# A change to a kernel

A Trainium2 kernel in raw Bass for eight cores. Each change is traced through the code before it is run; then its result is given, and at the end why.

## The inputs

From the reference program:

~~~python
D_MODEL = 1024
BATCH = 8
SEQ = 2048
DEPTH = 1
GRID_W = 64
MIX_WIDTH = D_MODEL
FOURIER_WIDTH = MIX_WIDTH // 2
N_FOURIER_GROUPS = 4
FG_DIM = FOURIER_WIDTH // N_FOURIER_GROUPS
NA_WIDTH = MIX_WIDTH - FOURIER_WIDTH
HEAD_DIM = 64
NA_HEADS = NA_WIDTH // HEAD_DIM
WIN_R_MAX = 8
WIN_C = 16
IN_COLS = FOURIER_WIDTH + 3 * NA_WIDTH
D_FF = 2816
CONV_W = 3
N_MOD = 6
EPS = 1e-6
NEG_INF = -1e30
kernel_name = "hybrid_fourier_natten_convffn_adaln"
def setup_inputs(seed: int = 0) -> dict:
    key = jax.random.key(seed)
    ks = jax.random.split(key, 20)
    L, D = DEPTH, D_MODEL
    nrm = jax.random.normal
    return {
        "x": nrm(ks[0], (BATCH, SEQ, D), jnp.float32),
        "c": nrm(ks[1], (BATCH, D), jnp.float32),
        "w_ada": nrm(ks[2], (L, D, N_MOD * D), jnp.float32) * (0.5 * D ** -0.5),
        "b_ada": nrm(ks[3], (L, N_MOD * D), jnp.float32) * 0.02,
        "g_mix": 1.0 + 0.02 * nrm(ks[4], (L, D), jnp.float32),
        "w_in": nrm(ks[5], (L, D, IN_COLS), jnp.float32) * D ** -0.5,
        "w_four": nrm(ks[6], (L, N_FOURIER_GROUPS, FG_DIM, FG_DIM), jnp.float32) * FG_DIM ** -0.5,
        "rpb": nrm(ks[7], (L, NA_HEADS, 2 * WIN_R_MAX - 1, 2 * WIN_C - 1), jnp.float32) * 0.1,
        "g_four_out": 1.0 + 0.02 * nrm(ks[8], (L, FOURIER_WIDTH), jnp.float32),
        "g_na_out": 1.0 + 0.02 * nrm(ks[9], (L, NA_WIDTH), jnp.float32),
        "w_out": nrm(ks[10], (L, MIX_WIDTH, D), jnp.float32) * MIX_WIDTH ** -0.5,
        "g_ffn": 1.0 + 0.02 * nrm(ks[11], (L, D), jnp.float32),
        "w_up": nrm(ks[12], (L, D, 2 * D_FF), jnp.float32) * D ** -0.5,
        "conv_w": nrm(ks[13], (L, CONV_W, 2 * D_FF), jnp.float32) * CONV_W ** -0.5,
        "conv_b": nrm(ks[14], (L, 2 * D_FF), jnp.float32) * 0.02,
        "w_down": nrm(ks[15], (L, D_FF, D), jnp.float32) * D_FF ** -0.5,
        "g_final": 1.0 + 0.02 * nrm(ks[16], (D,), jnp.float32),
    }
~~~

## The kernel

This version passes the check below. Parts that the changes do not touch are left out, as marked.

~~~python
import math
from contextlib import ExitStack
import numpy as np
import ml_dtypes
import concourse.bass as bass
import concourse.mybir as mybir
from concourse.bass_utils import run_bass_kernel_spmd
F32 = mybir.dt.float32
BF16 = mybir.dt.bfloat16
AF = mybir.ActivationFunctionType
ALU = mybir.AluOpType
D = 1024
S = 2048
NT = 16
DFF = 2816
NFC = 22
EPS = 1e-6
ENGS = ("pe", "act", "dve", "pool", "sp")
TAIL = {"pe": 150.0, "act": 180.0, "dve": 150.0, "pool": 200.0, "sp": 50.0}
DMA_RATE = 270.0
DMA_LAT = 2300.0
DMA_ISSUE = {"sp": 450.0, "pool": 650.0, "act": 450.0}
DMA_FLIGHT = 2600000
class Bank:
    __slots__ = ("n", "pool", "phys", "left", "ops", "done_at", "members", "after")
    def __init__(self, n, pool):
        self.n = n
        self.pool = pool
        self.phys = None
        self.left = 0
        self.ops = []
        self.members = []
        self.after = ()
        self.done_at = 0.0
# ... lines 35 to 37 left out
class Prog:
    G = 64
    def __init__(self, small_end):
        self.ops = []
        self.w = {}
        self.r = {}
        self.base = {}
        self.small_end = small_end
        self.cls = 0.0
        self.dma_last = {}
        self.tag = ""
# ... lines 49 to 85 left out
    def add(self, engs, fn, dur, reads=(), writes=(), banks=(), keys_r=(), keys_w=(), dma=None, nbytes=0, prio=None, tag=None):
        op = Op()
        op.idx = len(self.ops)
        op.engs = (engs,) if isinstance(engs, str) else tuple(engs)
        op.fn = fn
        op.dur = dur
        op.prio = (self.cls if prio is None else prio, op.idx)
        op.preds = {}
        op.succs = []
        op.banks = []
        op.dma = dma
        op.nbytes = nbytes
        op.signal = False
        op.start = None
        op.tag = tag or self.tag
        rset, wset = set(), set()
        for a in reads:
            rset |= self.reg(a)
        for a in writes:
            wset |= self.reg(a)
        rset |= set(("k", k) for k in keys_r)
        wset |= set(("k", k) for k in keys_w)
        def dep(d, raw):
            if d is None or d is op:
                return
            op.preds[d] = op.preds.get(d, False) or raw
        for g in rset:
            dep(self.w.get(g), True)
        for g in wset:
            dep(self.w.get(g), False)
            for d in self.r.get(g, ()):
                dep(d, False)
        for b, i in banks:
            if b not in op.banks:
                op.banks.append(b)
                b.left += 1
                b.members.append(op)
            for q in (range(b.n) if i is None else ((i,) if isinstance(i, int) else i)):
                g = ("b", id(b), q)
                dep(self.w.get(g), True)
                self.w[g] = op
        for g in rset:
            self.r.setdefault(g, set()).add(op)
        for g in wset:
            self.w[g] = op
            self.r[g] = set()
        if dma is not None:
            dep(self.dma_last.get(dma), True)
            self.dma_last[dma] = op
        self.ops.append(op)
        return op
# ... lines 137 to 150 left out
        def gate(op):
            t = op.nbytes
            for d in reversed(flight):
                t += d.nbytes
                if t > DMA_FLIGHT:
                    return d
            return None
        def push(op):
            for e in op.engs:
                cand[e].append(op)
# ... lines 161 to 269 left out
    def emit(self, nc, final_groups):
# ... lines 271 to 313 left out
        with ExitStack() as st:
            esem = {e: st.enter_context(nc.semaphore("s_" + e)) for e in ENGS}
            dsem = {g: st.enter_context(nc.semaphore("d_" + g)) for g in cnt}
# ... lines 317 to 341 left out
            def _(eng):
                run("pe", eng)
            @block.scalar
            def _(eng):
                run("act", eng)
            @block.vector
            def _(eng):
                run("dve", eng)
            @block.gpsimd
            def _(eng):
                run("pool", eng)
            @block.sync
            def _(eng):
                run("sp", eng)
def mm_ns(n, m=128):
    return max(n / 2.4 + 2.5, 56.0 if m > 64 else 30.0)
def act_ns(n, psum, ptr=0, accum=False):
    return n / 1.2 + (50 if psum else 93) + 93 * ptr + (93 if accum else 0)
def dve_ns(n, mode=1.0, ptr=0):
    return n / (0.96 * mode) + 65 + 61 * ptr
def _rs(r):
    return min(max(r - 4, 0), 24)
U_SLOTS = (1, 2, -2, 3, 4, 5, 6, 7)
# ... lines 365 to 367 left out
    kc = p % 64
# ... lines 369 to 405 left out
_CONST = None
def _layout_inputs(inp):
    global _CONST
    if _CONST is None:
        _CONST = _host_constants()
    f32 = np.float32
    def bc(v):
        return np.ascontiguousarray(np.broadcast_to(np.asarray(v, f32)[None, :], (128, v.shape[0])))
    def col(v, nch):
        return np.asarray(v, f32).reshape(nch, 128).T
# ... lines 416 to 425 left out
    w_in = np.asarray(inp["w_in"][0], f32)
    wi = np.zeros((16, 128, 1024), f32)
    cols = [1024 + 128 * j for j in range(4)] + [512 + 128 * j for j in range(4)] + [128 * j for j in range(4)]
    for j, c0 in enumerate(cols):
# ... lines 430 to 433 left out
    colp = np.concatenate(
        [col(b_ada[1024 * b:1024 * (b + 1)], 8) for b in (1, 0, 4, 3)]
        + [col(inp["g_mix"][0], 8), col(inp["g_ffn"][0], 8), col(inp["g_four_out"][0], 4), col(inp["g_na_out"][0], 4),
           np.asarray(inp["conv_w"][0], f32).reshape(3, 44, 128).transpose(2, 0, 1).reshape(128, 132),
           col(inp["conv_b"][0], 44)], axis=1)
# ... lines 439 to 459 left out
def build_nc():
    nc = bass.Bass("TRN2", target_bir_lowering=False)
    def din(name, shape, dt=F32):
        return nc.dram_tensor(name, shape, dt, kind="ExternalInput").ap()
    x = din("x", [S, D])
    ccol = din("ccol", [128, 8])
    w_ada = din("w_ada", [6, 4, 128, 8, 256])
# ... lines 467 to 469 left out
    w_in = din("w_in", [16, 128, 1024])
# ... lines 471 to 474 left out
    colp_d = din("colp", [128, 232])
# ... lines 476 to 478 left out
    y_out = nc.dram_tensor("y", [S, D], F32, kind="ExternalOutput").ap()
    x2_d = nc.dram_tensor("x2s", [S, D], F32, kind="Internal").ap()
    K = 1024
    BASE = nc.sbuf_base + (-nc.sbuf_base) % 64
    P = Prog(BASE + 3200)
    st = ExitStack()
    def T(name, off, shape, dt):
        n = int(np.prod(shape[1:])) * (2 if dt == BF16 else 4)
        assert BASE + off + n <= 229368, (name, off, n)
        t = nc.alloc_sbuf_tensor_at(name, list(shape), dt, offset=BASE + off)
        P.base[t.name] = BASE + off
        return t[:]
    with st:
        ps = st.enter_context(nc.psum_tensor("ps", [128, 8, 512], F32))
        pos = [0]
        def small(name, shape, dt):
            n = int(np.prod(shape[1:])) * (2 if dt == BF16 else 4)
            t = T(name, pos[0], shape, dt)
            pos[0] += n + (-n) % 32
            return t
        ctab = small("ctab_s", [128, 514], BF16)
        colp = small("colp_s", [128, 232], F32)
# ... lines 501 to 503 left out
        epsb = small("epsb", [128, 1], F32)
        G1 = small("G1", [128, 8], F32)
        G2 = small("G2", [128, 8], F32)
        sh1 = small("sh1", [128, 8], BF16)
        sh2 = small("sh2", [128, 8], F32)
        bcol = small("bcol", [128, 12], F32)
        ss = small("ss", [128, 5, 16], F32)
        rstd = small("rstd", [128, 5, 16], F32)
        rden = small("rden", [128, 4, 4], F32)
        ue5 = small("ue5", [128, 4], BF16)
# ... lines 514 to 521 left out
        gmix = colp[:, 32:40]
# ... lines 523 to 527 left out
        win = T("win", R0, [128, 12, 8, 128], BF16)
        winv = T("winv", R0 + 24 * K, [128, 8, 512], BF16)
        hT2 = T("hT2", R0, [128, 8, S], BF16)
        ftab = T("ftab_s", R0, [128, 4, 4, 512], BF16)
        PQ = T("PQ", R0 + 16 * K, [128, 4, 4, 512], BF16)
        R1 = R0 + 32 * K
        hT = [T(f"hT{i}", R1 + i * 8 * K, [128, 8, 512], BF16) for i in range(2)]
        ue = T("ue", R1, [128, 4, 1024], BF16)
        fy = [T(f"fy{i}", R1 + o * K, [128, 512], F32) for i, o in enumerate((12, 14, 0, 2))]
        yfb = [T(f"yfb{i}", R1 + 4 * K + i * K, [128, 512], BF16) for i in range(4)]
# ... lines 538 to 540 left out
        R2 = R1 + 16 * K
        pT = [T(f"pT{i}", R2 + i * 2 * K, [128, 2, 4, 128], BF16) for i in range(3)]
        pX = [T(f"pX{i}", R2 + 6 * K + i * 2 * K, [128, 2, 4, 2, 64], BF16) for i in range(2)]
        peX = [T(f"peX{i}", R2 + 10 * K + i * K, [128, 512], BF16) for i in range(2)]
        NWUP = 6
        wup = [T(f"wup{i}", R2 + i * 2 * K, [128, 8, 128], BF16) for i in range(NWUP)]
        raw = [T(f"raw{i}", R2 + 12 * K + i * 2 * K, [128, 1024], BF16) for i in range(2)]
        gt1 = T("gt1", R2 + 12 * K, [128, D], F32)
        sgm = T("sgm", R2 + 12 * K, [128, S], BF16)
        R3 = R2 + 16 * K
        U = T("U", R3, [128, 4, 2, 8, 128], BF16)
        UX = T("UX", R3 + 16 * K, [128, 512], BF16)
        Q0 = R3 + 17 * K
        mst = [T(f"mst{i}", o_, [128, 8, 256], F32) for i, o_ in enumerate((R3, R3 + 8 * K, Q0 + 32 * K, Q0 + 40 * K))]
        qT = T("qT", Q0, [128, NT, 4, 128], BF16)
        yna = T("yna", Q0, [128, NT, 4, 128], BF16)
        kT = T("kT", Q0 + 32 * K, [128, 4, S], BF16)
        Vx = T("Vx", Q0 + 48 * K, [128, NT, 8, 65], BF16)
# ... lines 559 to 563 left out
        R4 = R3 + 88 * K
        assert O0 + 6 * K <= R4
        uT = T("uT", R4, [128, 4, S], BF16)
        yfT = T("yfT", R4, [128, 4, S], BF16)
        wd = T("wd", R4, [128, NFC, D], BF16)
        NSTG = 4
        stg = [T(f"stg{i}", R4 + 16 * K + i * 4 * K, [128, 1024], F32) for i in range(NSTG)]
        stb = [T(f"stb{i}", R4 + 16 * K + i * 4 * K, [128, 8, 256], BF16) for i in range(NSTG)]
        xs = [T(f"xs{i}", R4 + 32 * K + i * 4 * K, [128, D], F32) for i in range(3)]
        wo = T("wo", R4 + 16 * K, [128, 8, 1024], BF16)
        NXR = 7
        xr = [T(f"xr{i}", (R1 if i < 4 else R4 + 16 * K) + i * 4 * K, [128, D], F32) for i in range(NXR)]
        gt2 = T("gt2", R4 + 44 * K, [128, D], F32)
        bv = T("bv", R4 + 44 * K, [128, 512], F32)
        xn = [T(f"xn{i}", R4 + 48 * K + i * 2 * K, [128, D], BF16) for i in range(2)]
        gfin = T("gfin_s", R4 + 48 * K, [128, D], F32)
        AB = T("AB", R4 + 48 * K, [128, 2, 4, 128], BF16)
        wf = T("wf", R4 + 50 * K, [128, 4, 128], BF16)
        p512 = T("p512", R4 + 51 * K, [128, 512], BF16)
        NXD = 4
# ... lines 584 to 586 left out
        SB_ = [0, 2]
        FB_ = [4, 5, 6, 7]
        MB_ = [0, 4]
        DB_ = [0, 1, 2, 3, 4, 5, 6, 7]
        def V(b, i, lo, hi, p0=0, p1=128):
            return ps[p0:p1, b.phys + i, lo:hi]
        def Vb(b, i=0):
            return ps[:, b.phys + i, :].bitcast(BF16)
        def dma(q, out, in_, sem, nbytes, reads=(), writes=(), keys_r=(), keys_w=(), tag="dma", prio=None):
            sem = sem + ("w" if q == "pool" else "")
            P.add(q, lambda e: e.dma_start(out=out, in_=in_), 0, reads=reads, writes=writes, keys_r=keys_r, keys_w=keys_w,
                  dma=sem, nbytes=nbytes, prio=prio, tag=tag)
        def load(q, out, in_, sem, nbytes, tag="load", **kw):
            dma(q, out, in_, sem, nbytes, writes=[out], tag=tag, **kw)
        def mms(banks, items, tag, dur=None, extra_r=()):
            rd = []
            t = 0.0
            for of, l, r, s0, s1 in items:
                rd += [l, r]
                n = int(np.prod([d[1] for d in list(r.ap)[1:]]))
                m = int(np.prod([d[1] for d in list(l.ap)[1:]]))
                t += mm_ns(n, m)
            def fn(e):
                return [e.matmul(of(), lhsT=l, rhs=r, start=s0, stop=s1) for of, l, r, s0, s1 in items]
            return P.add("pe", fn, dur or t, reads=rd, banks=banks, tag=tag)
        def trs(banks, items, tag):
            def fn(e):
                return [e.transpose(out=of(), in_=i, identity=ident) for of, i in items]
            return P.add("pe", fn, 60.0 * len(items), reads=[i for _, i in items] + [ident], banks=banks, tag=tag)
        def nfree(ap):
            return int(np.prod([d[1] for d in list(ap.ap)[1:]]))
        def ACT(out, in_, func, n, scale=None, bias=None, accum=None, banks=(), reads=None, writes=None, tag="act", psum_out=False):
            kw = {}
            ptr = 0
            rd = [] if callable(in_) else [in_]
            wr = [out]
            for nm, v in (("scale", scale), ("bias", bias)):
                if v is not None:
                    kw[nm] = v
                    if not isinstance(v, float):
                        rd.append(v)
                        ptr += 1
            if accum is not None:
                kw["accum_out"] = accum
                wr.append(accum)
            return P.add("act", lambda e: e.activation(out=out, in_=(in_() if callable(in_) else in_), func=func, **kw),
                         act_ns(n, callable(in_), ptr, accum is not None), reads=rd, writes=wr, banks=banks, tag=tag)
        def TT(eng, out, in0, in1, op, n, mode=1.0, banks=(), tag="tt"):
            rd = [a for a in (in0, in1) if not callable(a)]
            d = dve_ns(n, mode) if eng == "dve" else n * 2.2 / 1.2 + 100
            return P.add(eng, lambda e: e.tensor_tensor(out=out, in0=in0() if callable(in0) else in0,
                                                        in1=in1() if callable(in1) else in1, op=op),
                         d, reads=rd, writes=[out], banks=banks, tag=tag)
        def STT(out, in0, s, in1, op0, op1, n, banks=(), tag="stt"):
            rd = [a for a in (in0, in1) if not callable(a)] + ([] if isinstance(s, float) else [s])
            return P.add("dve", lambda e: e.scalar_tensor_tensor(out=out, in0=in0() if callable(in0) else in0, scalar=s,
                                                                 in1=in1() if callable(in1) else in1, op0=op0, op1=op1),
                         dve_ns(n, 1.0, 0 if isinstance(s, float) else 1), reads=rd, writes=[out], banks=banks, tag=tag)
        def TS(out, in0, s1, op0, n, mode=1.0, s2=None, op1=None, banks=(), tag="ts"):
            rd = ([] if callable(in0) else [in0]) + [s for s in (s1, s2) if s is not None and not isinstance(s, float) and not callable(s)]
            def fn(e):
                kw = dict(scalar1=s1() if callable(s1) else s1, scalar2=s2, op0=op0)
                if op1 is not None:
                    kw["op1"] = op1
                return e.tensor_scalar(out=out, in0=in0() if callable(in0) else in0, **kw)
            return P.add("dve", fn, dve_ns(n, mode, sum(not isinstance(v, float) for v in (s1, s2) if v is not None)), reads=rd, writes=[out],
                         banks=banks, tag=tag)
        def EVAC(out, in_, n, banks, mode=1.0, scale=None, bias=None, tag="evac", engs=("act", "dve")):
            rd = [s for s in (scale, bias) if s is not None and not isinstance(s, float)]
            ptr = len(rd)
            picked = {}
            def fn(e):
                src = in_()
                if op.eng == "act":
                    if scale is None and bias is None:
                        return e.activation(out=out, in_=src, func=AF.Copy)
                    kw = {}
                    if scale is not None:
                        kw["scale"] = scale
                    if bias is not None:
                        kw["bias"] = bias
                    return e.activation(out=out, in_=src, func=AF.Identity, **kw)
                if scale is None and bias is None:
                    return e.tensor_copy(out=out, in_=src)
                if scale is None:
                    return e.tensor_scalar(out=out, in0=src, scalar1=bias, scalar2=None, op0=ALU.add)
                return e.tensor_scalar(out=out, in0=src, scalar1=scale, scalar2=bias, op0=ALU.mult, op1=ALU.add)
            op = P.add(engs, fn, {"act": act_ns(n, True, ptr), "dve": dve_ns(n, mode, ptr)}, reads=rd, writes=[out], banks=banks, tag=tag)
            return op
        def MEMSET(eng, ap, val, n, tag="memset"):
            return P.add(eng, lambda e: e.memset(ap, val), n * 0.9 + 100, writes=[ap], tag=tag)
        def CP(eng, out, in_, n, mode=1.0, banks=(), tag="copy"):
            rd = [] if callable(in_) else [in_]
            if eng == "act":
                return ACT(out, in_, AF.Copy, n, banks=banks, tag=tag)
            return P.add(eng, lambda e: e.tensor_copy(out=out, in_=in_() if callable(in_) else in_), dve_ns(n, mode),
                         reads=rd, writes=[out], banks=banks, tag=tag)
        def SCALE(out, in_, r_, n, tag):
            def fn(e):
                if op.eng == "act":
                    return e.activation(out=out, in_=in_, func=AF.Copy, scale=r_)
                return e.tensor_scalar(out=out, in0=in_, scalar1=r_, scalar2=None, op0=ALU.mult)
            op = P.add(("dve", "act"), fn, {"act": act_ns(n, False, 1), "dve": dve_ns(n, 2.0, 1)}, reads=[in_, r_], writes=[out], tag=tag)
            return op
        def rms(sidx, i, n):
            s_ = ss[:, sidx, i:i + 1]
            r_ = rstd[:, sidx, i:i + 1]
            ACT(r_, s_, AF.Ln, 1, scale=1.0 / n, bias=epsb, tag="ln")
            ACT(r_, r_, AF.Exp, 1, scale=-0.5, tag="rexp")
            return r_
        P.cls = 0.0
        load("sp", ccs, ccol, "c0", 4096)
        load("sp", ctab, ctab_d, "c1", 131072)
        load("sp", colp, colp_d, "c2", 118784)
        MEMSET("dve", epsb, EPS, 1)
        ACT(cse, ccs, AF.Exp, 8, scale=-1.0, tag="silu_c")
        TS(cse, cse, 1.0, ALU.add, 8, tag="silu_c")
        P.add("dve", lambda e: e.reciprocal(out=cse, in_=cse), 80, reads=[cse], writes=[cse], tag="silu_c")
        TT("dve", cs, ccs, cse, ALU.mult, 8, tag="silu_c")
        nstg = [0]
        def next_stg():
            k = nstg[0] % NSTG
            nstg[0] += 1
            return k
        def norm1(i):
            c0 = P.cls
            P.cls = min(c0, 0.45)
            norm1_(i, c0)
            P.cls = c0
        def norm1_(i, c0):
            xt = xs[i % 3]
            xh = xn[i % 2]
            load("sp", xt, x[i * 128:(i + 1) * 128, :], f"xs{i % 3}", 524288, tag="x", prio=c0)
            ACT(xh, xt, AF.Square, D, accum=ss[:, 0, i:i + 1], tag="sq1")
            r_ = rms(0, i, D)
            SCALE(xh, xt, r_, D, tag="xn1")
            b = Bank(1, FB_)
            trs([(b, None)], [((lambda c=c: Vb(b)[:, c * 128:(c + 1) * 128]), xh[:, c * 128:(c + 1) * 128]) for c in range(8)], "tr1")
            EVAC(hT[(i // 4) % 2][:, :, (i % 4) * 128:(i % 4 + 1) * 128], lambda: Vb(b).rearrange("p (c t) -> p c t", c=8), D,
                 [(b, None)], mode=2.0, tag="hT_ev")
        def mod_load(blk, q):
            k = next_stg()
            load("pool", stb[k], w_ada[blk, q], f"stg{k}", 1048576, tag="wada", prio=1.05)
            return stb[k]
        def mod_load32(blk, q):
            n = nmw[0]
            nmw[0] += 1
            st_ = mst[n % 4]
            k = next_stg()
            load("sp", st_, w_ada[blk, q], f"mst{n % 4}", 1048576, tag="wada")
            CP("act", stb[k][:, 0:4, :], st_[:, 0:4, :], 1024, tag="wada_cast")
            CP("dve", stb[k][:, 4:8, :], st_[:, 4:8, :], 1024, mode=2.0, tag="wada_cast")
            return stb[k]
        nmw = [0]
        def mod_col(blk, fin, ld=None):
            for q in range(4):
                w = (ld or mod_load)(blk, q)
                b = Bank(1, FB_)
                mms([(b, None)], [((lambda oc=oc, b=b: V(b, 0, oc, oc + 1)), w[:, kc, oc * 128:(oc + 1) * 128], cs[:, kc:kc + 1], kc == 0, kc == 7)
                                  for oc in range(2) for kc in range(8)], "mod")
                fin(b, slice(2 * q, 2 * q + 2))
        def fin_scale(dst, blk, gsrc):
            def f(b, s_):
                STT(dst[:, s_], lambda: V(b, 0, 0, 2), 1.0, bada[blk][:, s_], ALU.add, ALU.add, 2, banks=[(b, None)], tag="mod_fin")
                TT("dve", dst[:, s_], dst[:, s_], gsrc[:, s_], ALU.mult, 2, tag="mod_fin")
            return f
        def fin_shift(dst, blk):
            def f(b, s_):
                TT("dve", dst[:, s_], lambda: V(b, 0, 0, 2), bada[blk][:, s_], ALU.add, 2, banks=[(b, None)], tag="mod_fin")
            return f
        def mod_row(blk, dst, bsrc, sem):
            load("sp", dst, bsrc, sem, 524288, tag="brow")
            for q in range(4):
                w = mod_load(blk, q)
                b = Bank(1, FB_)
                mms([(b, None)], [((lambda b=b: V(b, 0, 0, 256)), cs[:, kc:kc + 1].broadcast_to([128, 128]), w[:, kc, :], kc == 0, kc == 7)
                                  for kc in range(8)], "mod")
                d_ = dst[:, q * 256:(q + 1) * 256]
                TT("dve", d_, (lambda b=b: V(b, 0, 0, 256)), d_, ALU.add, 256, banks=[(b, None)], tag="mod_fin")
        norm1(0)
        norm1(1)
        mod_col(1, fin_scale(G1, 1, gmix), mod_load32)
        norm1(2)
        norm1(3)
        mod_col(0, fin_shift(sh1, 0), mod_load32)
        for i in range(2):
            MEMSET("dve", pX[i], 0.0, 1024)
        MEMSET("dve", Vx[:, :, :, 64:65], 1.0, 128)
        nraw = [0]
        def piece_prep(j):
            k = next_stg()
            load("sp", stg[k], w_in[j], f"stg{k}", 524288, tag="w_in")
            r = raw[nraw[0] % 2]
            nraw[0] += 1
            if j < 12:
                dst = win[:, j, :, :]
                TT("dve", dst, stg[k].rearrange("p (c n) -> p c n", c=8), G1.unsqueeze(2).broadcast_to([128, 8, 128]), ALU.mult, 1024,
                   tag="w_in_sc")
            else:
                c0 = 2 * (j - 12)
                TT("dve", winv[:, c0:c0 + 2, :], stg[k].rearrange("p (c n) -> p c n", c=2),
                   G1[:, c0:c0 + 2].unsqueeze(2).broadcast_to([128, 2, 512]), ALU.mult, 1024, tag="w_in_sc")
            CP("act", r, stg[k], 1024, tag="w_in_raw")
            return r
        def bias_col(j, r):
            b = Bank(1, FB_)
            r3 = r.rearrange("p (c n) -> p c n", c=8)
            mms([(b, None)], [((lambda: V(b, 0, 0, 1)), r3[:, kc, :], sh1[:, kc:kc + 1], kc == 0, kc == 7) for kc in range(8)], "bias")
            TS(bcol[:, j:j + 1], lambda: V(b, 0, 0, 1), 0.125 if 4 <= j < 8 else 1.0, ALU.mult, 1, banks=[(b, None)], tag="bias_fin")
        def fm_group(tb, j):
            b = Bank(1, FB_)
            h = hT[tb % 2]
            mms([(b, None)], [((lambda: V(b, 0, 0, 512)), win[:, j, kc, :], h[:, kc, :], kc == 0, kc == 7) for kc in range(8)], f"inproj")
            c0 = P.cls
            P.cls = 0.45
            fm_evac(tb, j, b)
            P.cls = c0
        def fm_evac(tb, j, b):
            ts_ = slice(tb * 512, (tb + 1) * 512)
            bc_ = bcol[:, j:j + 1]
            if j < 4:
                EVAC(kT[:, j, ts_], lambda: V(b, 0, 0, 512), 512, [(b, None)], bias=bc_, tag="k_ev")
            elif j < 8:
                EVAC(qT[:, 4 * tb:4 * tb + 4, j - 4, :], lambda: V(b, 0, 0, 512).rearrange("p (t q) -> p t q", t=4), 512,
                     [(b, None)], scale=0.125, bias=bc_, tag="q_ev")
            else:
                EVAC(uT[:, j - 8, ts_], lambda: V(b, 0, 0, 512), 512, [(b, None)], bias=bc_, tag="u_ev")
        def v_group(tb, t):
            b = Bank(1, FB_)
            h = hT[tb % 2]
            mms([(b, None)], [((lambda: V(b, 0, 0, 512)), h[:, kc, t * 128:(t + 1) * 128], winv[:, kc, :], kc == 0, kc == 7)
                              for kc in range(8)], f"inproj")
            c0 = P.cls
            P.cls = 0.45
            TT("dve", Vx[:, 4 * tb + t, :, 0:64], lambda: V(b, 0, 0, 512).rearrange("p (h d) -> p h d", h=8),
               bv.rearrange("p (h d) -> p h d", h=8), ALU.add, 512, banks=[(b, None)], tag="v_ev")
            P.cls = c0
        P.cls = 1.0
        for j in list(range(8)):
            r = piece_prep(j)
            bias_col(j, r)
            for tb in range(2):
                if tb == 1 and j < 4:
                    norm1(4 + j)
            fm_group(0, j)
        b = Bank(1, FB_)
        for j in range(12, 16):
            r = piece_prep(j)
            r3 = r.rearrange("p (c n) -> p c n", c=2)
            for kk in range(2):
                kc = 2 * (j - 12) + kk
                mms([(b, None)], [((lambda b=b: V(b, 0, 0, 512)), sh1[:, kc:kc + 1].broadcast_to([128, 128]), r3[:, kk, :], kc == 0, kc == 7)],
                    "bias")
        CP("dve", bv, (lambda b=b: V(b, 0, 0, 512)), 512, banks=[(b, None)], tag="bias_fin")
        for t in range(4):
            v_group(0, t)
        for j in range(8):
            fm_group(1, j)
        for t in range(4):
            v_group(1, t)
        for k9 in range(9):
            k = next_stg()
            if k9 < 8:
                load("sp", stg[k], utab_d[k9], f"stg{k}", 524288, tag="utab")
                ACT(U[:, k9 // 2, k9 % 2, :, :].rearrange("p m n -> p (m n)"), stg[k], AF.Exp, 1024, tag="utab_exp")
            else:
                load("sp", stg[k][:, 0:512], utab_d[8][:, 0:512], f"stg{k}", 262144, tag="utab")
                ACT(UX, stg[k][:, 0:512], AF.Exp, 512, tag="utab_exp")
        for j in range(8, 12):
            r = piece_prep(j)
            bias_col(j, r)
            for tb in range(2):
                fm_group(tb, j)
        nun = [0]
        nho = [0]
        SLOT = {m: k for k, m in enumerate(U_SLOTS)}
# ... lines 863 to 923 left out
            bt = Bank(1, FB_)
            trs([(bt, None)], [((lambda c=c: Vb(bt)[:, c * 128:(c + 1) * 128]), ob[:, c * 128:(c + 1) * 128]) for c in range(4)], "tro")
            EVAC(yna[:, i, :, :].rearrange("p c t -> p (c t)"), lambda: Vb(bt)[:, 0:512], 512, [(bt, None)], mode=2.0, tag="yna_ev")
        def inproj(tb, part):
            P.cls = 1.0
            if part == 0:
                for i in range(4):
                    norm1(4 * tb + i)
                for j in range(8):
                    fm_group(tb, j)
                for t in range(4):
                    v_group(tb, t)
            else:
                for j in range(8, 12):
                    fm_group(tb, j)
        def attention(tiles):
            P.cls = 0.5
            for i in tiles:
                attn_tile(i)
        attention(range(0, 2))
        P.cls = 0.2
        mod_row(2, gt1, bgt1_d, "bgt1")
        attention(range(2, 6))
        inproj(2, 0)
        inproj(2, 1)
        P.cls = 0.2
        mod_col(4, fin_scale(G2, 4, gffn))
        mod_col(3, fin_shift(sh2, 3))
        attention(range(6, 10))
        inproj(3, 1) if False else None
        P.cls = 1.0
        for i in range(4):
            norm1(12 + i)
        for j in list(range(8, 12)) + list(range(8)):
            fm_group(3, j)
        for t in range(4):
            v_group(3, t)
        P.cls = 0.2
# ... lines 962 to 971 left out
        P.cls = 0.3
# ... lines 973 to 986 left out
        def fold(f, g, tt_):
            src = uT[:, g, 1024 + 512 * f:1536 + 512 * f] if f < 2 else ue[:, g, 512 * (f - 2):512 * (f - 1)]
            return src[:, tt_ * 128:(tt_ + 1) * 128]
        b = Bank(1, FB_)
        mms([(b, None)], [((lambda g=g, b=b: V(b, 0, g * 128, (g + 1) * 128, 0, 1)), ue5[:, g:g + 1], AB[:, 0, g, :], True, True) for g in range(4)],
            "p512")
        CP("dve", p512[0:1, :], (lambda b=b: V(b, 0, 0, 512, 0, 1)), 512, banks=[(b, None)], tag="p512_ev")
        for f in (0, 2, 1, 3):
            for tt_ in range(4):
                b = Bank(1, FB_)
                mms([(b, None)], [((lambda g=g, b=b: V(b, 0, g * 128, (g + 1) * 128)), fold(f, g, tt_), AB[:, f // 2, g, :], True, True)
# ... lines 998 to 1001 left out
        nss = [0]
        def four_tile(par, kt):
# ... lines 1004 to 1016 left out
            for sg in range(2):
                y = fy[nfy[0] % 4]
                nfy[0] += 1
                TT("dve", y, lambda: V(ba, 0, 0, 512), fb_, ALU.subtract if sg == 0 else ALU.add, 512, banks=[(ba, None)], tag="fy")
                if par == 0 and kt == 0 and sg == 1:
                    b1 = Bank(1, FB_)
                    mms([(b1, None)], [((lambda: V(b1, 0, 0, 512, 0, 1)), altc, PQ[:, 0, t, :], t == 0, False) for t in range(4)]
                        + [((lambda: V(b1, 0, 0, 512, 0, 1)), e0c, p512, False, True)], "dft")
# ... lines 1025 to 1027 left out
                n_ = nss[0]
                nss[0] += 1
                ACT(yb, y, AF.Square, 512, accum=ss[:, 2, n_:n_ + 1], tag="sqf")
                r_ = rms(2, n_, 512)
                SCALE(yb, y, r_, 512, tag="yfb")
                ys.append(yb)
            bt = Bank(1, FB_)
            trs([(bt, None)], [((lambda c=c: Vb(bt)[:, c * 128:(c + 1) * 128]), ys[c // 4][:, (c % 4) * 128:(c % 4 + 1) * 128]) for c in range(8)],
                "trf")
# ... lines 1037 to 1045 left out
        for kt in range(4):
            for par in range(2):
                four_tile(par, kt)
        P.cls = 0.4
# ... lines 1050 to 1053 left out
        P.cls = 2.0
        XSLOT = (5, 6, 0, 1, 2, 3, 4, 5, 6, 0, 1, 2, 3, 4, 5, 6)
# ... lines 1056 to 1070 left out
        def norm2(tg):
            for cp in range(4):
                b = Bank(1, FB_)
                last_tr2[:] = [trs([(b, None)], [((lambda kk=kk, t=t, b=b: Vb(b)[:, kk * 512 + t * 128:kk * 512 + (t + 1) * 128]),
                                   xn2[(4 * tg + t) % 8][:, (2 * cp + kk) * 128:(2 * cp + kk + 1) * 128])
                                  for t in range(4) for kk in range(2)], "tr2")] + last_tr2[:3]
                for kk in range(2):
                    kc = 2 * cp + kk
                    EVAC(hT2[:, kc, tg * 512:(tg + 1) * 512], lambda kk=kk, b=b: Vb(b)[:, kk * 512:(kk + 1) * 512], 512, [(b, None)],
                         mode=2.0, scale=G2[:, kc:kc + 1], bias=sh2[:, kc:kc + 1], tag="h2_ev")
# ... lines 1081 to 1084 left out
        P.cls = 3.0
# ... lines 1086 to 1125 left out
        P.cls = 3.5
# ... lines 1127 to 1137 left out
        P.cls = 4.0
# ... lines 1139 to 1158 left out
        P.emit(nc, final_groups=[f"yo{i}" for i in range(NXD)])
    build_nc.prog = P
    return nc
_NC_CACHE = None
def kernel(**inputs):
    global _NC_CACHE
    inp = {k: np.asarray(v) for k, v in inputs.items()}
    maps = _layout_inputs(inp)
    if _NC_CACHE is None:
        _NC_CACHE = build_nc()
    nc = _NC_CACHE
    res = run_bass_kernel_spmd(nc, maps, core_ids=list(range(8)))
    return np.stack([np.asarray(res.results[b]["y"], dtype=np.float32) for b in range(8)], axis=0)
~~~

## The check

Each version is built for the chip and then run in the instruction-level simulator with its race detector on. The run must end, and the outputs must be finite and agree with the reference within bounds. A version can fail by a data race, a semaphore race, a deadlock, NaN or inf, wrong values, a read of memory that it has not written, or a refusal by the build. The simulator fills memory that was never written with NaN and refuses most reads of bytes that still belong to an earlier tile.

## Change 1, to the kernel above

~~~diff
--- before.py
+++ after.py
@@ -507,6 +507,7 @@
         sh1 = small("sh1", [128, 8], BF16)
         sh2 = small("sh2", [128, 8], F32)
         bcol = small("bcol", [128, 12], F32)
+        bub = small("bub", [128, 4], BF16)
         ss = small("ss", [128, 5, 16], F32)
         rstd = small("rstd", [128, 5, 16], F32)
         rden = small("rden", [128, 4, 4], F32)
@@ -531,7 +532,7 @@
         ftab = T("ftab_s", R0, [128, 4, 4, 512], BF16)
         PQ = T("PQ", R0 + 16 * K, [128, 4, 4, 512], BF16)
         R1 = R0 + 32 * K
-        hT = [T(f"hT{i}", R1 + i * 8 * K, [128, 8, 512], BF16) for i in range(2)]
+        hT = [T(f"hT{i}", o_, [128, 8, 512], BF16) for i, o_ in enumerate((R1, R1 + 8 * K, R1 + 49 * K + 16 * K))]
         ue = T("ue", R1, [128, 4, 1024], BF16)
         fy = [T(f"fy{i}", R1 + o * K, [128, 512], F32) for i, o in enumerate((12, 14, 0, 2))]
         yfb = [T(f"yfb{i}", R1 + 4 * K + i * K, [128, 512], BF16) for i in range(4)]
@@ -544,14 +545,13 @@
         peX = [T(f"peX{i}", R2 + 10 * K + i * K, [128, 512], BF16) for i in range(2)]
         NWUP = 6
         wup = [T(f"wup{i}", R2 + i * 2 * K, [128, 8, 128], BF16) for i in range(NWUP)]
-        raw = [T(f"raw{i}", R2 + 12 * K + i * 2 * K, [128, 1024], BF16) for i in range(2)]
         gt1 = T("gt1", R2 + 12 * K, [128, D], F32)
         sgm = T("sgm", R2 + 12 * K, [128, S], BF16)
         R3 = R2 + 16 * K
         U = T("U", R3, [128, 4, 2, 8, 128], BF16)
         UX = T("UX", R3 + 16 * K, [128, 512], BF16)
         Q0 = R3 + 17 * K
-        mst = [T(f"mst{i}", o_, [128, 8, 256], F32) for i, o_ in enumerate((R3, R3 + 8 * K, Q0 + 32 * K, Q0 + 40 * K))]
+        mst = [T(f"mst{i}", o_, [128, 8, 256], F32) for i, o_ in enumerate((R3, R3 + 8 * K, Q0, Q0 + 8 * K))]
         qT = T("qT", Q0, [128, NT, 4, 128], BF16)
         yna = T("yna", Q0, [128, NT, 4, 128], BF16)
         kT = T("kT", Q0 + 32 * K, [128, 4, S], BF16)
@@ -566,17 +566,20 @@
         uT = T("uT", R4, [128, 4, S], BF16)
         yfT = T("yfT", R4, [128, 4, S], BF16)
         wd = T("wd", R4, [128, NFC, D], BF16)
-        NSTG = 4
+        NSTG = 3
         stg = [T(f"stg{i}", R4 + 16 * K + i * 4 * K, [128, 1024], F32) for i in range(NSTG)]
         stb = [T(f"stb{i}", R4 + 16 * K + i * 4 * K, [128, 8, 256], BF16) for i in range(NSTG)]
-        xs = [T(f"xs{i}", R4 + 32 * K + i * 4 * K, [128, D], F32) for i in range(3)]
+        xs = [T(f"xs{i}", o_, [128, D], F32) for i, o_ in enumerate(
+            [R4 + 32 * K + i * 4 * K for i in range(3)] + [R4 + 28 * K] + [Q0 + 48 * K + i * 4 * K for i in range(4)])]
         wo = T("wo", R4 + 16 * K, [128, 8, 1024], BF16)
         NXR = 7
         xr = [T(f"xr{i}", (R1 if i < 4 else R4 + 16 * K) + i * 4 * K, [128, D], F32) for i in range(NXR)]
         gt2 = T("gt2", R4 + 44 * K, [128, D], F32)
         bv = T("bv", R4 + 44 * K, [128, 512], F32)
-        xn = [T(f"xn{i}", R4 + 48 * K + i * 2 * K, [128, D], BF16) for i in range(2)]
+        xn = [T(f"xn{i}", o_, [128, D], BF16) for i, o_ in enumerate(
+            [Q0 + 24 * K + i * 2 * K for i in range(4)] + [R4 + 48 * K, R4 + 50 * K, R2 + 12 * K, R2 + 14 * K])]
         gfin = T("gfin_s", R4 + 48 * K, [128, D], F32)
+        brow0 = T("brow0", R4 + 44 * K + 2 * K, [128, 512], F32)
         AB = T("AB", R4 + 48 * K, [128, 2, 4, 128], BF16)
         wf = T("wf", R4 + 50 * K, [128, 4, 128], BF16)
         p512 = T("p512", R4 + 51 * K, [128, 512], BF16)
@@ -670,6 +673,8 @@
                     return e.tensor_copy(out=out, in_=src)
                 if scale is None:
                     return e.tensor_scalar(out=out, in0=src, scalar1=bias, scalar2=None, op0=ALU.add)
+                if bias is None:
+                    return e.tensor_scalar(out=out, in0=src, scalar1=scale, scalar2=None, op0=ALU.mult)
                 return e.tensor_scalar(out=out, in0=src, scalar1=scale, scalar2=bias, op0=ALU.mult, op1=ALU.add)
             op = P.add(engs, fn, {"act": act_ns(n, True, ptr), "dve": dve_ns(n, mode, ptr)}, reads=rd, writes=[out], banks=banks, tag=tag)
             return op
@@ -688,16 +693,15 @@
                 return e.tensor_scalar(out=out, in0=in_, scalar1=r_, scalar2=None, op0=ALU.mult)
             op = P.add(("dve", "act"), fn, {"act": act_ns(n, False, 1), "dve": dve_ns(n, 2.0, 1)}, reads=[in_, r_], writes=[out], tag=tag)
             return op
-        def rms(sidx, i, n):
-            s_ = ss[:, sidx, i:i + 1]
-            r_ = rstd[:, sidx, i:i + 1]
-            ACT(r_, s_, AF.Ln, 1, scale=1.0 / n, bias=epsb, tag="ln")
-            ACT(r_, r_, AF.Exp, 1, scale=-0.5, tag="rexp")
+        def rms(sidx, i, n, m=1):
+            s_ = ss[:, sidx, i:i + m]
+            r_ = rstd[:, sidx, i:i + m]
+            ACT(r_, s_, AF.Ln, m, scale=1.0 / n, bias=epsb, tag="ln")
+            ACT(r_, r_, AF.Exp, m, scale=-0.5, tag="rexp")
             return r_
         P.cls = 0.0
         load("sp", ccs, ccol, "c0", 4096)
         load("sp", ctab, ctab_d, "c1", 131072)
-        load("sp", colp, colp_d, "c2", 118784)
         MEMSET("dve", epsb, EPS, 1)
         ACT(cse, ccs, AF.Exp, 8, scale=-1.0, tag="silu_c")
         TS(cse, cse, 1.0, ALU.add, 8, tag="silu_c")
@@ -708,22 +712,30 @@
             k = nstg[0] % NSTG
             nstg[0] += 1
             return k
-        def norm1(i):
+        def norm1(tb, prio):
             c0 = P.cls
             P.cls = min(c0, 0.45)
-            norm1_(i, c0)
+            hats = []
+            for t in range(4):
+                i = 4 * tb + t
+                k = t + 4 if tb == 1 else t
+                xt = xs[k]
+                xh = xn[i % 8]
+                load("sp", xt, x[i * 128:(i + 1) * 128, :], f"xs{k}", 524288, tag="x", prio=prio)
+                ACT(xh, xt, AF.Square, D, accum=ss[:, 0, i:i + 1], tag="sq1")
+                hats.append((xt, xh))
+            r_ = rms(0, 4 * tb, D, 4)
+            for t, (xt, xh) in enumerate(hats):
+                SCALE(xh, xt, r_[:, t:t + 1], D, tag="xn1")
+            for cp in range(4):
+                b = Bank(1, FB_)
+                trs([(b, None)], [((lambda kk=kk, t=t, b=b: Vb(b)[:, kk * 512 + t * 128:kk * 512 + (t + 1) * 128]),
+                                   hats[t][1][:, (2 * cp + kk) * 128:(2 * cp + kk + 1) * 128]) for t in range(4) for kk in range(2)], "tr1")
+                for kk in range(2):
+                    kc = 2 * cp + kk
+                    EVAC(hT[tb % 3][:, kc, :], lambda kk=kk, b=b: Vb(b)[:, kk * 512:(kk + 1) * 512], 512, [(b, None)],
+                         mode=2.0, scale=G1[:, kc:kc + 1], tag="hT_ev")
             P.cls = c0
-        def norm1_(i, c0):
-            xt = xs[i % 3]
-            xh = xn[i % 2]
-            load("sp", xt, x[i * 128:(i + 1) * 128, :], f"xs{i % 3}", 524288, tag="x", prio=c0)
-            ACT(xh, xt, AF.Square, D, accum=ss[:, 0, i:i + 1], tag="sq1")
-            r_ = rms(0, i, D)
-            SCALE(xh, xt, r_, D, tag="xn1")
-            b = Bank(1, FB_)
-            trs([(b, None)], [((lambda c=c: Vb(b)[:, c * 128:(c + 1) * 128]), xh[:, c * 128:(c + 1) * 128]) for c in range(8)], "tr1")
-            EVAC(hT[(i // 4) % 2][:, :, (i % 4) * 128:(i % 4 + 1) * 128], lambda: Vb(b).rearrange("p (c t) -> p c t", c=8), D,
-                 [(b, None)], mode=2.0, tag="hT_ev")
         def mod_load(blk, q):
             k = next_stg()
             load("pool", stb[k], w_ada[blk, q], f"stg{k}", 1048576, tag="wada", prio=1.05)
@@ -733,15 +745,15 @@
             nmw[0] += 1
             st_ = mst[n % 4]
             k = next_stg()
-            load("sp", st_, w_ada[blk, q], f"mst{n % 4}", 1048576, tag="wada")
+            load("sp", st_, w_ada[blk, q], f"mst{n % 4}", 1048576, tag="wada", prio=0.0)
             CP("act", stb[k][:, 0:4, :], st_[:, 0:4, :], 1024, tag="wada_cast")
             CP("dve", stb[k][:, 4:8, :], st_[:, 4:8, :], 1024, mode=2.0, tag="wada_cast")
             return stb[k]
         nmw = [0]
-        def mod_col(blk, fin, ld=None):
+        def mod_col(blk, fin, ld=None, pool=FB_):
             for q in range(4):
                 w = (ld or mod_load)(blk, q)
-                b = Bank(1, FB_)
+                b = Bank(1, pool)
                 mms([(b, None)], [((lambda oc=oc, b=b: V(b, 0, oc, oc + 1)), w[:, kc, oc * 128:(oc + 1) * 128], cs[:, kc:kc + 1], kc == 0, kc == 7)
                                   for oc in range(2) for kc in range(8)], "mod")
                 fin(b, slice(2 * q, 2 * q + 2))
@@ -763,39 +775,19 @@
                                   for kc in range(8)], "mod")
                 d_ = dst[:, q * 256:(q + 1) * 256]
                 TT("dve", d_, (lambda b=b: V(b, 0, 0, 256)), d_, ALU.add, 256, banks=[(b, None)], tag="mod_fin")
-        norm1(0)
-        norm1(1)
-        mod_col(1, fin_scale(G1, 1, gmix), mod_load32)
-        norm1(2)
-        norm1(3)
-        mod_col(0, fin_shift(sh1, 0), mod_load32)
-        for i in range(2):
-            MEMSET("dve", pX[i], 0.0, 1024)
-        MEMSET("dve", Vx[:, :, :, 64:65], 1.0, 128)
-        nraw = [0]
-        def piece_prep(j):
-            k = next_stg()
-            load("sp", stg[k], w_in[j], f"stg{k}", 524288, tag="w_in")
-            r = raw[nraw[0] % 2]
-            nraw[0] += 1
-            if j < 12:
-                dst = win[:, j, :, :]
-                TT("dve", dst, stg[k].rearrange("p (c n) -> p c n", c=8), G1.unsqueeze(2).broadcast_to([128, 8, 128]), ALU.mult, 1024,
-                   tag="w_in_sc")
+        def piece(j):
+            dst = win[:, j, :, :].rearrange("p c n -> p (c n)") if j < 12 else winv[:, 2 * (j - 12):2 * (j - 12) + 2, :].rearrange("p c n -> p (c n)")
+            load("pool", dst, w_in[j], f"win{j % 4}", 524288, tag="w_in", prio=0.0)
+        def bias_col(j):
+            b = Bank(1, FB_)
+            mms([(b, None)], [((lambda: V(b, 0, 0, 1)), win[:, j, kc, :], sh1[:, kc:kc + 1], kc == 0, kc == 7) for kc in range(8)], "bias")
+            if j < 8:
+                TS(bcol[:, j:j + 1], lambda: V(b, 0, 0, 1), 0.125, ALU.mult, 1, banks=[(b, None)], tag="bias_fin")
             else:
-                c0 = 2 * (j - 12)
-                TT("dve", winv[:, c0:c0 + 2, :], stg[k].rearrange("p (c n) -> p c n", c=2),
-                   G1[:, c0:c0 + 2].unsqueeze(2).broadcast_to([128, 2, 512]), ALU.mult, 1024, tag="w_in_sc")
-            CP("act", r, stg[k], 1024, tag="w_in_raw")
-            return r
-        def bias_col(j, r):
-            b = Bank(1, FB_)
-            r3 = r.rearrange("p (c n) -> p c n", c=8)
-            mms([(b, None)], [((lambda: V(b, 0, 0, 1)), r3[:, kc, :], sh1[:, kc:kc + 1], kc == 0, kc == 7) for kc in range(8)], "bias")
-            TS(bcol[:, j:j + 1], lambda: V(b, 0, 0, 1), 0.125 if 4 <= j < 8 else 1.0, ALU.mult, 1, banks=[(b, None)], tag="bias_fin")
+                TS(bub[:, j - 8:j - 7], lambda: V(b, 0, 0, 1), float(S), ALU.mult, 1, banks=[(b, None)], tag="bias_fin")
         def fm_group(tb, j):
             b = Bank(1, FB_)
-            h = hT[tb % 2]
+            h = hT[tb % 3]
             mms([(b, None)], [((lambda: V(b, 0, 0, 512)), win[:, j, kc, :], h[:, kc, :], kc == 0, kc == 7) for kc in range(8)], f"inproj")
             c0 = P.cls
             P.cls = 0.45
@@ -805,15 +797,15 @@
             ts_ = slice(tb * 512, (tb + 1) * 512)
             bc_ = bcol[:, j:j + 1]
             if j < 4:
-                EVAC(kT[:, j, ts_], lambda: V(b, 0, 0, 512), 512, [(b, None)], bias=bc_, tag="k_ev")
+                EVAC(kT[:, j, ts_], lambda: V(b, 0, 0, 512), 512, [(b, None)], tag="k_ev")
             elif j < 8:
                 EVAC(qT[:, 4 * tb:4 * tb + 4, j - 4, :], lambda: V(b, 0, 0, 512).rearrange("p (t q) -> p t q", t=4), 512,
                      [(b, None)], scale=0.125, bias=bc_, tag="q_ev")
             else:
-                EVAC(uT[:, j - 8, ts_], lambda: V(b, 0, 0, 512), 512, [(b, None)], bias=bc_, tag="u_ev")
+                EVAC(uT[:, j - 8, ts_], lambda: V(b, 0, 0, 512), 512, [(b, None)], tag="u_ev")
         def v_group(tb, t):
             b = Bank(1, FB_)
-            h = hT[tb % 2]
+            h = hT[tb % 3]
             mms([(b, None)], [((lambda: V(b, 0, 0, 512)), h[:, kc, t * 128:(t + 1) * 128], winv[:, kc, :], kc == 0, kc == 7)
                               for kc in range(8)], f"inproj")
             c0 = P.cls
@@ -821,29 +813,44 @@
             TT("dve", Vx[:, 4 * tb + t, :, 0:64], lambda: V(b, 0, 0, 512).rearrange("p (h d) -> p h d", h=8),
                bv.rearrange("p (h d) -> p h d", h=8), ALU.add, 512, banks=[(b, None)], tag="v_ev")
             P.cls = c0
+        norm1(0, 0.0)
+        load("sp", colp, colp_d, "c2", 118784)
+        mod_col(1, fin_scale(G1, 1, gmix), mod_load32, [0, 1, 2, 3])
         P.cls = 1.0
-        for j in list(range(8)):
-            r = piece_prep(j)
-            bias_col(j, r)
+        for j in range(4):
+            piece(j)
+        norm1(1, 0.0)
+        for j in range(8, 12):
+            piece(j)
+        norm1(2, 0.0)
+        P.cls = 0.0
+        mod_col(0, fin_shift(sh1, 0), mod_load32)
+        for i in range(2):
+            MEMSET("dve", pX[i], 0.0, 1024)
+        P.cls = 1.0
+        for j in list(range(4, 8)) + list(range(12, 16)):
+            piece(j)
+        for tb in range(2):
+            for j in range(4):
+                fm_group(tb, j)
+        for j in range(8, 12):
             for tb in range(2):
-                if tb == 1 and j < 4:
-                    norm1(4 + j)
-            fm_group(0, j)
+                fm_group(tb, j)
+        for j in list(range(4)) + list(range(8, 12)):
+            fm_group(2, j)
+        for j in range(4, 8):
+            bias_col(j)
+            for tb in range(3):
+                fm_group(tb, j)
         b = Bank(1, FB_)
-        for j in range(12, 16):
-            r = piece_prep(j)
-            r3 = r.rearrange("p (c n) -> p c n", c=2)
-            for kk in range(2):
-                kc = 2 * (j - 12) + kk
-                mms([(b, None)], [((lambda b=b: V(b, 0, 0, 512)), sh1[:, kc:kc + 1].broadcast_to([128, 128]), r3[:, kk, :], kc == 0, kc == 7)],
-                    "bias")
+        mms([(b, None)], [((lambda b=b: V(b, 0, 0, 512)), sh1[:, kc:kc + 1].broadcast_to([128, 128]), winv[:, kc, :], kc == 0, kc == 7)
+                          for kc in range(8)], "bias")
         CP("dve", bv, (lambda b=b: V(b, 0, 0, 512)), 512, banks=[(b, None)], tag="bias_fin")
-        for t in range(4):
-            v_group(0, t)
-        for j in range(8):
-            fm_group(1, j)
-        for t in range(4):
-            v_group(1, t)
+        MEMSET("dve", Vx[:, :, :, 64:65], 1.0, 128)
+        for tb in range(3):
+            for t in range(4):
+                v_group(tb, t)
+        P.cls = 0.45
         for k9 in range(9):
             k = next_stg()
             if k9 < 8:
@@ -852,11 +859,9 @@
             else:
                 load("sp", stg[k][:, 0:512], utab_d[8][:, 0:512], f"stg{k}", 262144, tag="utab")
                 ACT(UX, stg[k][:, 0:512], AF.Exp, 512, tag="utab_exp")
+        P.cls = 1.0
         for j in range(8, 12):
-            r = piece_prep(j)
-            bias_col(j, r)
-            for tb in range(2):
-                fm_group(tb, j)
+            bias_col(j)
         nun = [0]
         nho = [0]
         SLOT = {m: k for k, m in enumerate(U_SLOTS)}
@@ -924,36 +929,19 @@
             bt = Bank(1, FB_)
             trs([(bt, None)], [((lambda c=c: Vb(bt)[:, c * 128:(c + 1) * 128]), ob[:, c * 128:(c + 1) * 128]) for c in range(4)], "tro")
             EVAC(yna[:, i, :, :].rearrange("p c t -> p (c t)"), lambda: Vb(bt)[:, 0:512], 512, [(bt, None)], mode=2.0, tag="yna_ev")
-        def inproj(tb, part):
-            P.cls = 1.0
-            if part == 0:
-                for i in range(4):
-                    norm1(4 * tb + i)
-                for j in range(8):
-                    fm_group(tb, j)
-                for t in range(4):
-                    v_group(tb, t)
-            else:
-                for j in range(8, 12):
-                    fm_group(tb, j)
         def attention(tiles):
             P.cls = 0.5
             for i in tiles:
                 attn_tile(i)
-        attention(range(0, 2))
+        attention(range(0, 6))
+        P.cls = 1.0
+        norm1(3, 0.5)
         P.cls = 0.2
         mod_row(2, gt1, bgt1_d, "bgt1")
-        attention(range(2, 6))
-        inproj(2, 0)
-        inproj(2, 1)
-        P.cls = 0.2
         mod_col(4, fin_scale(G2, 4, gffn))
         mod_col(3, fin_shift(sh2, 3))
         attention(range(6, 10))
-        inproj(3, 1) if False else None
         P.cls = 1.0
-        for i in range(4):
-            norm1(12 + i)
         for j in list(range(8, 12)) + list(range(8)):
             fm_group(3, j)
         for t in range(4):
@@ -991,6 +979,10 @@
         mms([(b, None)], [((lambda g=g, b=b: V(b, 0, g * 128, (g + 1) * 128, 0, 1)), ue5[:, g:g + 1], AB[:, 0, g, :], True, True) for g in range(4)],
             "p512")
         CP("dve", p512[0:1, :], (lambda b=b: V(b, 0, 0, 512, 0, 1)), 512, banks=[(b, None)], tag="p512_ev")
+        b = Bank(1, FB_)
+        mms([(b, None)], [((lambda g=g, b=b: V(b, 0, g * 128, (g + 1) * 128, 0, 1)), bub[:, g:g + 1], AB[:, 0, g, :], True, True) for g in range(4)],
+            "brow0")
+        CP("dve", brow0[0:1, :], (lambda b=b: V(b, 0, 0, 512, 0, 1)), 512, banks=[(b, None)], tag="brow0_ev")
         for f in (0, 2, 1, 3):
             for tt_ in range(4):
                 b = Bank(1, FB_)
@@ -1018,6 +1010,8 @@
                 y = fy[nfy[0] % 4]
                 nfy[0] += 1
                 TT("dve", y, lambda: V(ba, 0, 0, 512), fb_, ALU.subtract if sg == 0 else ALU.add, 512, banks=[(ba, None)], tag="fy")
+                if par == 0 and kt == 0 and sg == 0:
+                    TT("dve", y[0:1, :], y[0:1, :], brow0[0:1, :], ALU.add, 512, tag="fy0")
                 if par == 0 and kt == 0 and sg == 1:
                     b1 = Bank(1, FB_)
                     mms([(b1, None)], [((lambda: V(b1, 0, 0, 512, 0, 1)), altc, PQ[:, 0, t, :], t == 0, False) for t in range(4)]
@@ -1028,9 +1022,11 @@
                 n_ = nss[0]
                 nss[0] += 1
                 ACT(yb, y, AF.Square, 512, accum=ss[:, 2, n_:n_ + 1], tag="sqf")
-                r_ = rms(2, n_, 512)
-                SCALE(yb, y, r_, 512, tag="yfb")
-                ys.append(yb)
+                ys.append((yb, y))
+            r_ = rms(2, nss[0] - 2, 512, 2)
+            for sg in range(2):
+                SCALE(ys[sg][0], ys[sg][1], r_[:, sg:sg + 1], 512, tag="yfb")
+            ys = [yb for yb, _ in ys]
             bt = Bank(1, FB_)
             trs([(bt, None)], [((lambda c=c: Vb(bt)[:, c * 128:(c + 1) * 128]), ys[c // 4][:, (c % 4) * 128:(c % 4 + 1) * 128]) for c in range(8)],
                 "trf")
~~~

### Trace

1. The hunks in the diff's order.
- `bub` [128,4] BF16 is added to the small area, 32 bytes after padding.
- `hT` grows to three buffers: R1, R1+8K and R1+65K, the last being Q0+16K.
- `raw` is removed. `mst[2..3]` move to Q0 and Q0+8K.
- `NSTG` drops to 3, `xs` grows to 8, `xn` grows to 8, and `brow0` is placed at R4+46K.
- EVAC gains a scale-only DVE form. `rms` takes a width m. The `colp` load moves.
- `norm1` works per block of four tiles and its evacuation scales by `G1`. `mod_col` gets a `pool` argument.
- `piece` replaces `piece_prep`, using a casting pool DMA into `win`/`winv`. `bias_col` writes `bcol` only for j in 4..7 and `bub` for j in 8..11.
- k and u evacuations lose their bias. The prologue is reordered. `inproj` is removed and `norm1(3)` moves.
- `brow0` is computed and added to row 0 of one `fy`. The Fourier statistics are taken in pairs.

2. Addresses of the moved buffers. qT is 16*4*128*2 = 16K at Q0, kT is 16K at Q0+32K, and Vx is 16640 bytes at Q0+48K. `hT[2]` covers Q0+16K to Q0+24K, and `xn[0..3]` cover Q0+24K to Q0+32K. `xs[4..7]` cover Q0+48K to Q0+64K, inside Vx. Do they destroy a live Vx? The memset `MEMSET("dve", Vx[:, :, :, 64:65], 1.0, 128)` now follows `norm1(1, 0.0)` in program order, and so does every `v_group`. `norm1(3)` uses k = t, which is 0..3. Vx is intact. Lines 559 to 563 are left out, so other tenants of Q0+16K are unknown.

3. Staging. `stg` 0..2 end at R4+28K, `xs[3]` is R4+28K to R4+32K, and `xs[0..2]` run to R4+44K. These are disjoint. `mst[2]` and `mst[3]` lie in qT, whose first write (`fm_group` with j=4) comes after both `mod_col(1)` and `mod_col(0)` in program order. `add` turns each overlap into a predecessor edge through `self.w` and `self.r`.

4. `xn[6]` and `xn[7]` sit at R2+12K and R2+14K, where `gt1` lives. `norm1(3, 0.5)` is added before `mod_row(2, gt1, ...)`, so the transposes read the hats before the row load overwrites them.

5. Weights. `load("pool", dst, w_in[j], ...)` casts F32 to BF16. The Trainium skill's DMA page allows a cast only from GpSimd (SWDGE), which is the queue used. Both sides are [128,1024]. The semaphores `win0w` to `win3w` chain through `dma_last`, so two transfers on one semaphore do not overlap.

6. Algebra of the dropped biases. A k bias adds q·b, the same for all keys of a query, and the softmax normalisation cancels it. A u bias is constant in time, so it reaches only frequency 0 as S times the bias. `float(S)`, `bub` and `brow0` supply that, added to row 0 at par 0, kt 0, sg 0. Whether the DFT tables carry a scale is in lines left out (`_host_constants`). `brow0` also shares bytes with the upper half of `gt2`, and the place where `gt2` is loaded is left out. Neither can be decided here.

7. The moved scale. `norm1` now ends in `EVAC(hT[tb % 3][:, kc, :], ..., scale=G1[:, kc:kc + 1], tag="hT_ev")`. Who writes `G1` before the first such read? The new prologue is, in order:
`norm1(0, 0.0)`
`load("sp", colp, colp_d, "c2", 118784)`
`mod_col(1, fin_scale(G1, 1, gmix), mod_load32, [0, 1, 2, 3])`.
The only writers of `G1` are the STT and TT in `fin_scale`, which `mod_col` adds afterwards.

8. Could the builder's scheduling repair this order? `P.add` runs at the call. EVAC passes `reads=rd` with `rd` holding `G1[:, kc:kc+1]`. At that point `self.w.get(g)` for those bytes is None, so `dep` returns without an edge. The eight evacuations of block 0 (cp 0..3, kk 0..1) are recorded in `self.r[g]`.

9. Next, `fin_scale` for q=0 writes `dst[:, 0:2]`. The loop `for d in self.r.get(g, ())` makes the STT depend on the evacuations that read those bytes. The edge therefore points from reader to writer. The recorded order is evacuation first, then the write of `G1`. Priorities can move only ready operations, and an operation with that predecessor is not ready until the evacuation has been placed. The bodies of `schedule` and `place` are left out, but the edges that `add` builds are printed.

10. Does another write fill the bytes of `G1` first? `G1` is a `small` buffer with an offset of its own. The earlier operations write `ccs`, `ctab`, `epsb`, `cse`, `cs`, `xs`, `xn`, `ss`, `rstd` and `hT`, and none of them covers it. In the earlier version `norm1_` evacuated with no scale, and `G1` was first read by `piece_prep`, after `mod_col(1)`. Every schedule of the new program thus has block 0 scaled by never-written bytes, NaN in the simulator.

11. Remaining reads. `norm1(1)` and `norm1(2)` follow `mod_col(1)` and read a written `G1`. `sh1` is written by `mod_col(0)` before `bias_col(4)` and before the `bv` matmuls. `bub` is written by `bias_col(8..11)` before the `brow0` matmul. `colp` is loaded before `bada` and `gmix` are used. `ctab`, the probable source of `ident`, is loaded at the start. `brow0[0:1, :]` is written before `fy0` reads it.

12. PSUM. `mod_col(1)` takes banks from [0,1,2,3] while `norm1` takes from `FB_`, 4 to 7. With block 0's evacuations waiting on no `G1` writer, no cycle arises between them.

13. Weighing. The read of `G1` by the eight `hT_ev` operations of `norm1(0)` comes ahead of its only writers, with an edge that enforces that order. It is met at the very start and on every schedule. The `brow0` overlap and the table scale are only possible and come much later. The forecast is a read of never-written memory, with NaN as the nearest alternative label.

Verdict before the run: it reads memory that it has not written, or goes out of bounds (chance of passing: 3 in 100).

### Result

The version read memory that it had not written, or went out of bounds.

~~~text
RuntimeError: Attempt to read data for sbuf tensor G1_49 (id: 12) accessed memory that's uninitialized
~~~

## Trying a fix

Steps 7 to 10 found this fault. The message's tensor G1_49 is `G1`, read as the `scale` of block 0's `hT_ev` evacuations; 49 and id 12 only label it. `fin_scale` must be recorded before the `hT_ev` evacuations of `norm1(0, 0.0)`; moving the call keeps the folded scale.

~~~diff
--- before.py
+++ after.py
@@ -814,7 +814,7 @@
                bv.rearrange("p (h d) -> p h d", h=8), ALU.add, 512, banks=[(b, None)], tag="v_ev")
             P.cls = c0
-        norm1(0, 0.0)
         load("sp", colp, colp_d, "c2", 118784)
         mod_col(1, fin_scale(G1, 1, gmix), mod_load32, [0, 1, 2, 3])
+        norm1(0, 0.0)
         P.cls = 1.0
         for j in range(4):
~~~

`P.add` now finds the `fin_scale` writers in `self.w` and gives each block 0 evacuation an edge from them. Those evacuations may hold all four `FB_` banks while waiting, but `mod_col(1)` works in banks 0 to 3, so no cycle arises. No buffer grows. What remains is what the stop could hide: `brow0` overlapping `gt2`, whose load is left out, and the DFT table scale. A pass is likelier than not. Chance of passing: 77 in 100.

The patched version passed the check.

The pass confirms that block 0's evacuations need `G1`'s writers added before them; the patched version was not run on a chip. This cures the fault: the order is now a true read-after-write edge. It gives up the earlier place of block 0's `x` loads, which at equal class now rank by index behind the `w_ada` loads of `mod_col(1)`. Moving the evacuation loop alone would keep that place.

## Why change 1 failed

The rule comes from the code: `P.add` gives an operation edges to the writers added before it, and a writer added later waits for the reader instead. The old kernel evacuated `hT` without a scale, and each of its reads of `G1` was added after the STT that writes those columns. A chip would be harmed too (not run): block 0 would be scaled by whatever bytes lay in `G1`.

The trace in hindsight. The forecast was right. Step 7 found the cause, and steps 8 and 9 decided it. The count of eight evacuations recounts correctly (4 values of cp times 2 of kk), as do the addresses of `hT[2]`, `xs[4..7]` and `brow0`. One statement of step 10 is false, without effect on the verdict: in the earlier version `G1` was first read by the TT of `fin_scale`, right after the STT wrote it, and only then by `piece_prep`. Step 8's "is None" rests on `reg`, which is left out; a granule shared with a neighbour could add an edge, but not one to the later writers. The patched version keeps `brow0` where it was and the same use of `float(S)`, and it passes, so neither doubt of step 6 breaks the check in the simulator; the chip is not settled by that.

To carry over. When a scale moves from a weight preparation into an earlier evacuation, check that the operation producing the scale is added before that evacuation, because this builder takes dependencies from the order of `P.add` calls and turns a late writer into one that waits for the reader.
